# A change to a kernel

A Trainium2 kernel in Tile for eight cores. Each change is traced through the code before it is run; then its result is given, and at the end why.

## The reference

~~~python
import math
import jax, jax.numpy as jnp
from jax import lax
import numpy as np
D_MODEL = 1024
BATCH = 1
SEQ = 256
DEPTH = 2
N_MIXERS = 2
N_HEADS = 16
HEAD_DIM = D_MODEL // N_HEADS
D_ATTN = N_HEADS * HEAD_DIM
DILATED_GROUPS = ((128, 1), (512, 4), (2048, 16))
N_GROUPS = len(DILATED_GROUPS)
BLOCK = 128
D_FF = 7 * D_MODEL // 2
N_EXPERTS = 8
TOP_K = 2
RMS_EPS = 1e-6
kernel_name = 'hybrid_dilated_stickbreaking_moe'
def rmsnorm(x, g):
    xf = x.astype(jnp.float32)
    y = xf * lax.rsqrt(jnp.mean(xf * xf, axis=-1, keepdims=True) + RMS_EPS)
    return (y * g.astype(jnp.float32)).astype(x.dtype)
def alibi_slopes(n):
    return jnp.asarray(2.0 ** (-8.0 * np.arange(1, n + 1) / n), dtype=jnp.float32)
def dilated_window_branch(q, k, v, window, dilation, slopes):
    b, s, h, dh = q.shape
    span = window // dilation
    n_prev = -(-span // BLOCK)
    sub_len = s // dilation
    nb = -(-sub_len // BLOCK)
    sub_pad = nb * BLOCK
    def to_sub(t):
        t = t.reshape(b, sub_len, dilation, h, dh).transpose(0, 2, 1, 3, 4)
        t = jnp.pad(t, ((0, 0), (0, 0), (0, sub_pad - sub_len), (0, 0), (0, 0)))
        return t.reshape(b, dilation, nb, BLOCK, h, dh)
    def band(t):
        tp = jnp.pad(t, ((0, 0), (0, 0), (n_prev, 0), (0, 0), (0, 0), (0, 0)))
        return jnp.concatenate([tp[:, :, i:i + nb] for i in range(n_prev + 1)], axis=3)
    qb = to_sub(q)
    kband = band(to_sub(k))
    vband = band(to_sub(v)).astype(jnp.float32)
    nk = (n_prev + 1) * BLOCK
    a = jnp.arange(BLOCK)[:, None]
    m = jnp.arange(nk)[None, :]
    rel = n_prev * BLOCK + a - m
    kpos = (jnp.arange(nb) * BLOCK)[:, None, None] + (a - rel)[None]
    valid = ((rel >= 0) & (rel <= span))[None] & (kpos >= 0)
    bias = -slopes[:, None, None] * (rel * dilation).astype(jnp.float32)[None]
    scores = jnp.einsum('brnqhd,brnkhd->brnhqk', qb, kband,
                        preferred_element_type=jnp.float32) * (1.0 / math.sqrt(dh))
    scores = jnp.where(valid[None, None, :, None], scores + bias, -jnp.inf)
    s_max = jnp.max(scores, axis=-1, keepdims=True)
    p = jnp.exp(scores - s_max)
    z = jnp.sum(p, axis=-1)
    out = jnp.einsum('brnhqk,brnkhd->brnqhd', p, vband)
    z_q = z.transpose(0, 1, 2, 4, 3)
    out = out / z_q[..., None]
    lse = s_max[..., 0].transpose(0, 1, 2, 4, 3) + jnp.log(z_q)
    out = out.reshape(b, dilation, sub_pad, h, dh)[:, :, :sub_len]
    out = out.transpose(0, 2, 1, 3, 4).reshape(b, s, h, dh)
    lse = lse.reshape(b, dilation, sub_pad, h)[:, :, :sub_len]
    lse = lse.transpose(0, 2, 1, 3).reshape(b, s, h)
    return out, lse
def dilated_mixer(hn, w_in, w_out, slopes):
    b, s, _ = hn.shape
    proj = (hn @ w_in).reshape(b, s, N_GROUPS, 3, N_HEADS, HEAD_DIM)
    outs, lses = [], []
    for g, (window, dilation) in enumerate(DILATED_GROUPS):
        o, l = dilated_window_branch(proj[:, :, g, 0], proj[:, :, g, 1], proj[:, :, g, 2],
                                     window, dilation, slopes)
        outs.append(o)
        lses.append(l)
    wts = jax.nn.softmax(jnp.stack(lses, axis=0), axis=0)
    y = jnp.sum(wts[..., None] * jnp.stack(outs, axis=0), axis=0)
    return y.reshape(b, s, D_ATTN).astype(hn.dtype) @ w_out
def stick_breaking_mixer(hn, w_qkv, w_out):
    b, s, _ = hn.shape
    qkv = (hn @ w_qkv).reshape(b, s, 3, N_HEADS, HEAD_DIM)
    q, k, v = qkv[:, :, 0], qkv[:, :, 1], qkv[:, :, 2]
    scale = 1.0 / math.sqrt(HEAD_DIM)
    outs = []
    for blk in range(s // BLOCK):
        start = blk * BLOCK
        end = start + BLOCK
        z = jnp.einsum('bqhd,bkhd->bhqk', q[:, start:end], k[:, :end],
                       preferred_element_type=jnp.float32) * scale
        t_idx = start + jnp.arange(BLOCK)[:, None]
        s_idx = jnp.arange(end)[None, :]
        strict = s_idx < t_idx
        log_beta = jax.nn.log_sigmoid(z)
        log_1mb = jnp.where(strict, jax.nn.log_sigmoid(-z), 0.0)
        after = lax.cumsum(log_1mb, axis=3, reverse=True) - log_1mb
        att = jnp.where(strict, jnp.exp(log_beta + after), 0.0)
        outs.append(jnp.einsum('bhqk,bkhd->bqhd', att, v[:, :end].astype(jnp.float32)))
    y = jnp.concatenate(outs, axis=1)
    return y.reshape(b, s, D_ATTN).astype(hn.dtype) @ w_out
def swiglu(hn, w_gate_up, w_down):
    g, u = jnp.split(hn @ w_gate_up, 2, axis=-1)
    return (jax.nn.silu(g) * u) @ w_down
def moe_swiglu(hn, w_router, w_gate_up, w_down):
    logits = jnp.einsum('bsd,de->bse', hn, w_router, preferred_element_type=jnp.float32)
    top_val, top_idx = lax.top_k(logits, TOP_K)
    top_w = jax.nn.softmax(top_val, axis=-1)
    gates = jnp.sum(jax.nn.one_hot(top_idx, N_EXPERTS, dtype=jnp.float32) * top_w[..., None], axis=-2)
    y = jnp.zeros_like(hn)
    for e in range(N_EXPERTS):
        y = y + gates[..., e:e + 1].astype(hn.dtype) * swiglu(hn, w_gate_up[e], w_down[e])
    return y
def setup_float32(seed: int = 0) -> dict:
    key = jax.random.key(0)
    ks = jax.random.split(key, 14)
    n_a = (DEPTH + 1) // 2
    n_b = DEPTH // 2
    def w(k, shape, fan_in):
        return jax.random.normal(k, shape, jnp.float32) * (fan_in ** -0.5)
    return {
        'x': jax.random.normal(ks[0], (BATCH, SEQ, D_MODEL), jnp.float32),
        'mix_norm': 1.0 + 0.02 * jax.random.normal(ks[1], (DEPTH, D_MODEL), jnp.float32),
        'ffn_norm': 1.0 + 0.02 * jax.random.normal(ks[2], (DEPTH, D_MODEL), jnp.float32),
        'dil_w_in': w(ks[3], (n_a, D_MODEL, N_GROUPS * 3 * D_ATTN), D_MODEL),
        'dil_w_out': w(ks[4], (n_a, D_ATTN, D_MODEL), D_ATTN),
        'sb_w_qkv': w(ks[5], (n_b, D_MODEL, 3 * D_ATTN), D_MODEL),
        'sb_w_out': w(ks[6], (n_b, D_ATTN, D_MODEL), D_ATTN),
        'ffn_w_gate_up': w(ks[7], (n_a, D_MODEL, 2 * D_FF), D_MODEL),
        'ffn_w_down': w(ks[8], (n_a, D_FF, D_MODEL), D_FF),
        'moe_w_router': w(ks[9], (n_b, D_MODEL, N_EXPERTS), D_MODEL),
        'moe_w_gate_up': w(ks[10], (n_b, N_EXPERTS, D_MODEL, 2 * D_FF), D_MODEL),
        'moe_w_down': w(ks[11], (n_b, N_EXPERTS, D_FF, D_MODEL), D_FF),
        'final_norm': 1.0 + 0.02 * jax.random.normal(ks[12], (D_MODEL,), jnp.float32),
    }
def reference_float32(x, mix_norm, ffn_norm, dil_w_in, dil_w_out, sb_w_qkv, sb_w_out,
              ffn_w_gate_up, ffn_w_down, moe_w_router, moe_w_gate_up, moe_w_down, final_norm):
    slopes = alibi_slopes(N_HEADS)
    h = x
    for i in range(DEPTH):
        j = i // 2
        hn = rmsnorm(h, mix_norm[i])
        if i % N_MIXERS == 0:
            h = h + dilated_mixer(hn, dil_w_in[j], dil_w_out[j], slopes)
        else:
            h = h + stick_breaking_mixer(hn, sb_w_qkv[j], sb_w_out[j])
        hn = rmsnorm(h, ffn_norm[i])
        if i % 2 == 0:
            h = h + swiglu(hn, ffn_w_gate_up[j], ffn_w_down[j])
        else:
            h = h + moe_swiglu(hn, moe_w_router[j], moe_w_gate_up[j], moe_w_down[j])
    return rmsnorm(h, final_norm)
_drawn_inputs = setup_float32
def setup_float32(seed=0):
    import zlib
    import numpy as np
    out = dict(_drawn_inputs(seed))
    spreads = {}
    factors = {}
    for name, (base, spread) in spreads.items():
        noise = np.random.default_rng([zlib.crc32(name.encode()), seed]).standard_normal(out[name].shape)
        drawn = base * np.exp(spread * noise) if base else spread * noise
        out[name] = __import__('jax').numpy.asarray(drawn.astype(out[name].dtype))
    for name, factor in factors.items():
        out[name] = (out[name] * factor).astype(out[name].dtype)
    return out
def setup_inputs():
    return {k: jnp.asarray(v).astype(jnp.bfloat16) for k, v in setup_float32(0).items()}
def reference(**inputs):
    out = reference_float32(**{k: v.astype(jnp.float32) for k, v in inputs.items()})
    return jax.tree.map(lambda v: v.astype(jnp.bfloat16), out)
~~~

## The kernel

This version passes the check below. Parts that the changes do not touch are left out, as marked.

~~~python
import numpy as np
import ml_dtypes
from concourse import mybir
import concourse.bass as bass
BF = mybir.dt.bfloat16
F32 = mybir.dt.float32
I32 = mybir.dt.int32
AF = mybir.ActivationFunctionType
OP = mybir.AluOpType
AX = mybir.AxisListType
ALL = [list(range(8))]
NEG = -1e30
# ... lines 13 to 20 left out
        "ffn_w_down": (None, m, None),
    }
def _consts():
# ... lines 24 to 70 stand in the diff
            def __init__(self, m, nm):
                self.t = W.tile([128, 4096], BF, name=f"{nm}{m}", tag=f"wg{m}")
                self.o = 0
            def cut(self, shape, dt=BF):
                n = int(np.prod(shape[1:])) * (2 if dt == F32 else 1)
                ap = self.t[0:shape[0], self.o:self.o + n]
                self.o += n
                assert self.o <= 4096
                if dt == F32:
                    ap = ap.bitcast(F32)
                if len(shape) == 3:
                    ap = ap.rearrange("p (a b) -> p a b", a=shape[1])
                if len(shape) == 4:
                    ap = ap.rearrange("p (a b c) -> p a b c", a=shape[1], b=shape[2])
                return ap
        Z7, Z8, Z9, Z10, Z11, Z12, Z13 = (Region(m, "z") for m in range(7, 14))
        xt = Z7.cut([128, 2, 1024])
        rrow0 = Z7.cut([128, 256], F32)
        drow = Z7.cut([128, 2, 128])
        hnT = Z8.cut([128, 8, 256])
# ... lines 91 to 119 stand in the diff
        identF = idb[:, 0, :]
        slab0 = W.tile([128, 7, 1024], BF, name="slab0", tag="sl0")
        slab1 = W.tile([128, 2, 8, 448], BF, name="slab1", tag="sl1")
        slab2 = W.tile([128, 7, 1024], BF, name="slab2", tag="sl2")
        slab3 = W.tile([128, 7, 1024], BF, name="slab3", tag="sl3")
        def win(g, q):
            c = q * 3 + g
            sl = slab0[:, c, :] if c < 7 else slab2[:, c - 7, :]
# ... lines 128 to 138 left out
        def dma(**kw):
            return tc.keep_in_program_order(nc.sync.dma_start(**kw))
        def act_set(name):
            tc.keep_in_program_order(S.preload_act_table_set(name))
        LNEXP, SILU = "natural_log_exp_and_others", "silu_and_others"
        def adma(**kw):
            return tc.keep_in_program_order(nc.scalar.dma_start(**kw))
        dma(out=xt[:, 0, :], in_=x[0, 0:128, :])
# ... lines 147 to 153 stand in the diff
            dma(out=win(g, q), in_=w_in[0, :, bass.ds(pid * 128 + (g * 3072 + q * 1024), 128)].rearrange("(k p) c -> p k c", p=128))
        for g in range(3):
# ... lines 156 to 166 stand in the diff
        wgu = ins["ffn_w_gate_up"]
        for kh in range(2):
            for u in range(2):
# ... lines 170 to 188 stand in the diff
                wg[m] = W.tile([128, 2, 8, 256], BF, name=f"wg{m}", tag=f"wg{m}")
            return dma(out=wg[m][:, u, kh * 4:(kh + 1) * 4, :],
                       in_=mw[0, 0, kh * 512:(kh + 1) * 512, u * 3584 + m * 256:u * 3584 + (m + 1) * 256].rearrange("(k p) c -> p k c", p=128))
        for m in range(14):
            for u in range(2):
# ... lines 194 to 207 stand in the diff
                t, th = stream.pop(0)
                d = th()
                if first and after is not None:
# ... lines 211 to 229 stand in the diff
        yfin = P.tile([128, 256], BF, name="yfin")
        eps = P.tile([128, 1], F32, name="eps")
        G.memset(eps[:], EPS)
        sgs = [P.tile([128, 256], F32, name=f"msg{i}") for i in range(2)]
        for i in range(2):
            G.memset(sgs[i][:], 0.0)
        last = {}
        def rms_rstd(outt, ms):
            n = outt.shape[0]
            tmp = P.tile(list(outt.shape), F32, name="rtmp", tag="rtmp", bufs=2)
            last["ln"] = S.activation(tmp[:], ms, AF.Ln, bias=eps[0:n])
            last["rstd"] = S.activation(outt, tmp[:], AF.Exp, scale=-0.5)
        def owner_scale(ps, gi, out16):
            pv = ps.rearrange("p (f t) -> p f t", f=8)
            return V.tensor_tensor(out=out16.rearrange("p (f t) -> p f t", f=8), in0=pv,
                                   in1=gT[:, gi, :].unsqueeze(2).to_broadcast([128, 8, 32]), op=OP.mult)
        def owner_rstd(ps_pool, ps, rstd):
            pv = ps.rearrange("p (f t) -> p f t", f=8)
            sq = P.tile([128, 8, 32], BF, name="sqn", tag="sq")
# ... lines 249 to 261 stand in the diff
            evs = []
            for j in range(4):
                ps = ps_pool.tile([128, 512], F32, name="po", tag="mm")
# ... lines 265 to 273 left out
        with tc.psum_pool(name="pt", bufs=1) as PT:
# ... lines 275 to 277 left out
            for f in range(8):
                tp = PT.tile([128, 256], BF, name="tp", tag="tp", bufs=4)
# ... lines 280 to 296 left out
        with tc.collective(replica_groups=ALL, shared_outs=shared, sems=15) as cc:
            sems = list(cc.sems)
            def exchange_sum(j, pool):
                inc = cc.remote_dma_broadcast_einops(rs[:], part[:], remote_sem=sems[j], rearrange="R p S f -> S p R f")
# ... lines 301 to 307 left out
                inc = cc.remote_dma_broadcast_einops(dst, src, remote_sem=sems[j], repeat=pat, sizes=sizes)
                cc.wait_inc(sems[j], inc, acquire=[dst])
            with tc.psum_pool(name="pa", bufs=1) as PA:
# ... lines 311 to 318 stand in the diff
                        ps = PA.tile([128, 512], F32, name="qk", tag="mm", bufs=2)
                        for k in range(8):
                            T.matmul(ps[:, 0:256], win(g, q)[:, k, :], hnT[:, k, :], start=(k == 0), stop=(k == 7))
                        if q == 0:
                            V.scalar_tensor_tensor(out=qf[:, g, :], in0=ps[:, 0:256], scalar=0.125, in1=rrow0[:], op0=OP.mult, op1=OP.mult)
# ... lines 324 to 328 left out
                for half in range(2):
                    tp = PA.tile([128, 4, 128], BF, name="tpo", tag="mm", bufs=2)
# ... lines 331 to 346 left out
                for h in range(2):
                    s_ = sc[h]
                    nmx = P.tile([128, 2], F32, name=f"nmx{h}")
                    z = P.tile([128, 2], F32, name=f"z{h}")
                    rz = P.tile([128, 2], F32, name=f"rz{h}")
                    pr, dg = prs[h], dgs[h]
# ... lines 353 to 398 stand in the diff
                act_set(LNEXP)
                ps = (warm(PB, 7, **wk), exchange_sum(1, PB))[1]
                owner_scale(ps, 1, hn16[1][:])
                all_gather(5, ev[1][:], hn16[1][:], "R p f -> S p R f")
                owner_rstd(PB, ps, rown[1][:])
# ... lines 404 to 419 stand in the diff
                        hs = slice(h * 64, h * 64 + 64)
                        zt = PB.tile([128, 512], F32, name="zt", tag="zt", bufs=4)
                        T.matmul(zt[:, 0:128], ident, maskT, start=True, stop=False)
                        T.matmul(zt[:, 256:384], ident, maskT, start=False, stop=False)
                        T.matmul(zt[:, 0:128], kS[hs, 0:128], qS[hs, 0:128], start=False, stop=False)
# ... lines 425 to 427 left out
                for h in range(2):
# ... lines 429 to 432 left out
                    S.activation(sp[:], zm[:], AF.Ln, bias=1.0)
                    for w_ in (zx, sp):
                        T.matmul(lts[h][:, 0:256], ntri, w_[:, 0:256], start=False, stop=False)
                        T.matmul(lts[h][:, 128:256], none_, w_[:, 256:384], start=False, stop=False)
                        T.matmul(lts[h][:, 256:384], ntri, w_[:, 256:384], start=False, stop=(w_ is sp))
# ... lines 438 to 444 stand in the diff
                V.tensor_copy(vSt, vtp[:])
                yps = PB.tile([128, 512], F32, name="yps2", tag="mm")
                for h in range(2):
                    at = ats[h]
                    S.activation(at[:], lts[h][:, 0:384], AF.Exp)
                    hs = slice(h * 64, h * 64 + 64)
                    T.matmul(yps[hs, 0:256], vSt[:, 0, hs], at[:, 0:256], start=True, stop=False)
# ... lines 452 to 462 stand in the diff
                V.tensor_tensor(out=hg[:], in0=pv, in1=gT[:, 3, :].unsqueeze(2).to_broadcast([128, 8, 32]), op=OP.mult)
                hg16 = P.tile([128, 8, 32], BF, name="hg16", tag="hg16")
# ... lines 465 to 471 stand in the diff
                S.copy(lgs[:], lg[0:32, 0:9])
                all_gather(7, gall[:], lgs[:], "R (b t) e -> S (R t) b e", {"b": 2, "t": 16})
                for j in range(2):
                    tp = PB.tile([32, 512], BF, name="xtp", tag="mm")
# ... lines 476 to 482 left out
            with tc.psum_pool(name="pm", bufs=2) as PB:
                gus = [PB.tile([128, 2, 256], F32, name=f"mgu{i}", bufs=1) for i in range(4)]
# ... lines 485 to 502 left out
                ci = P.tile([1, 4], I32, name="ci")
# ... lines 504 to 509 left out
                for b in range(2):
                    V.tensor_scalar(out=Sel[:, b, :], in0=iota[:], scalar1=pos[:, b:b + 1], scalar2=sr[:, b:b + 1], op0=OP.is_equal, op1=OP.mult)
                td = P.tile([128, 2], F32, name="td")
                V.tensor_tensor(out=td[:], in0=top[:, :, 0], in1=top[:, :, 1], op=OP.subtract)
                V.tensor_tensor(out=td[:], in0=td[:], in1=rst[:], op=OP.mult)
                te = P.tile([128, 2], F32, name="te")
# ... lines 516 to 524 stand in the diff
                def dyn(ap, en, r=None):
                    return ap.shape_from_register((r or rN)[en])
                xe = ev[1]
                rN2 = {}
                for en in (ET.DVE, ET.Activation):
                    rN2[en] = engs[en].shape_register(2)
                    engs[en].move_shape([rN2[en]], [[(1, nN), (256, 2)]])
                for m in range(4):
# ... lines 533 to 538 left out
                    if m % 2 == 0:
                        V.tensor_copy(dyn(o, ET.DVE, rN2), dyn(ps[:], ET.DVE, rN2))
                    else:
                        S.activation(dyn(o, ET.Activation, rN2), dyn(ps[:], ET.Activation, rN2), AF.Copy)
# ... lines 543 to 549 stand in the diff
                V.tensor_scalar(out=ta[:], in0=te[:], scalar1=1.0, scalar2=None, op0=OP.add)
                tr = P.tile([128, 2], F32, name="tr")
                V.reciprocal(tr[:], ta[:])
                w2 = P.tile([128, 2], F32, name="w2")
                V.tensor_tensor(out=w2[:], in0=te[:], in1=tr[:], op=OP.mult)
# ... lines 555 to 562 left out
                SelT = P.tile([128, 2, 256], BF, name="SelT")
                hd = [ev[0][:, j, :] for j in range(8)]
                for j in range(28):
                    if j == 8:
                        Y2 = Region(2, "y")
                        hd += [Y2.cut([128, 256]) for _ in range(16)]
# ... lines 569 to 593 stand in the diff
                        for k in range(8):
                            T.matmul(dyn(gu[:, u, :], ET.PE), wt[:, u, k, (j % 2) * 128:(j % 2 + 1) * 128], dyn(xe[:, k, :], ET.PE), start=(k == 0), stop=(k == 7))
                    sg = sgs[j % 2]
                    S.activation(dyn(sg[:], ET.Activation), dyn(gu[:, 0, :], ET.Activation), AF.Silu)
# ... lines 598 to 636 stand in the diff
                    sem = sems[(3, 9, 12, 13)[m]]
                    inc = cc.remote_dma_broadcast_einops(rtok[:, :, fs], ptok[:, :, fs], remote_sem=sem,
                                                         rearrange="R (S t) b f -> S (R t) b f", sizes={"t": 16})
                    cc.wait_inc(sem, inc, acquire=[rtok[:, :, fs]])
                with tc.manual_schedule(engines={ET.PE}):
                    hp = PB.tile([128, 2, 128], F32, name="hp", tag="zt", bufs=2)
                    for f in range(8):
# ... lines 644 to 663 stand in the diff
                    for q in range(4):
                        for b in range(2):
                            T.matmul(hfin, qmat[:, b, 96 - 32 * q:224 - 32 * q], rtok[:, b, q * 256:(q + 1) * 256], start=False, stop=(q == 3 and b == 1))
                    sqf = P.tile([128, 256], BF, name="sqf", tag="sq")
                    ssf = P.tile([128, 1], F32, name="ssf")
                    S.activation(sqf[:], hfin, AF.Square, scale=1.0 / 32, accum_out=ssf[:])
                    ms = PB.tile([128, 512], F32, name="msf", tag="mm")
# ... lines 671 to 681 left out
~~~

## The check

Each version is built for the chip and then run in the instruction-level simulator with its race detector on. The run must end, and the outputs must be finite and agree with the reference within bounds. A version can fail by a data race, a semaphore race, a deadlock, NaN or inf, wrong values, a read of memory that it has not written, or a refusal by the build. The simulator fills memory that was never written with NaN and refuses most reads of bytes that still belong to an earlier tile. Tile gives a tile its slot at its first write; tiles of one tag take their slots in the order in which the code first writes them, while other ready work may be reordered; a deadlock over slots is found when the kernel is built.

## Change 1, to the kernel above

~~~diff
--- before.py
+++ after.py
@@ -24,47 +24,37 @@
     bf = ml_dtypes.bfloat16
     i = np.arange(128)
     ident = np.eye(128, dtype=np.float32)
-    maskT = np.where(i[:, None] < i[None, :], 0.0, NEG).astype(np.float32)
-    ntri = np.where(i[:, None] >= i[None, :], -1.0, 0.0).astype(np.float32)
-    none_ = -np.ones((128, 128), np.float32)
-    mean = np.full((128, 128), 1.0 / 1024, np.float32)
-    ones = np.ones((128, 128), np.float32)
     sut = np.where(i[:, None] < i[None, :], 1.0, 0.0).astype(np.float32)
-    blk = np.kron(np.ones((4, 4)), np.eye(32)).astype(np.float32)
-    cst = np.stack([ident, maskT, ntri, none_, mean, ones, sut, blk], 1).astype(bf)
-    sl = 2.0 ** (-8.0 * np.arange(1, 17) / 16)
-    mb = np.zeros((8, 128, 2, 2, 3, 128), np.float32)
+    cst = np.stack([ident, sut], 1).astype(bf)
+    mk = np.zeros((128, 2, 3, 128), np.float32)
     for o in range(2):
         rel = o * 128 + i[:, None] - i[None, :]
         for g, dil in enumerate((1, 4, 16)):
             ok = (rel >= 0) & (rel % dil == 0)
             if g == 0:
                 ok &= rel <= 128
-            for hd in range(16):
-                mb[hd // 2, :, hd % 2, o, g] = np.where(ok, -sl[hd] * rel, NEG)
-    mb = mb.reshape(8 * 128, 2 * 2 * 384).astype(bf)
+            mk[:, o, g] = np.where(ok, 0.0, NEG)
+    mk = mk.reshape(128, 768).astype(bf)
+    sl = 2.0 ** (-8.0 * np.arange(1, 17) / 16)
+    ab = (sl[:, None] * np.arange(256)[None, :]).astype(np.float32)
+    hi = ab.astype(bf)
+    lo = (ab - hi.astype(np.float32)).astype(bf)
+    al = np.stack([hi.reshape(8, 512), lo.reshape(8, 512)], 1).reshape(16, 512)
     onehot = np.zeros((8, 128, 8), np.float32)
     for e in range(8):
         onehot[e, :, e] = 1
     onehot = onehot.reshape(1024, 8)
-    qm = np.zeros((8, 16, 2, 224), np.float32)
-    for t in range(16):
-        for b in range(2):
-            qm[:, t, b, 96 + b * 16 + t] = 1
-    qm = qm.reshape(128, 2, 224).astype(bf)
-    iota = np.broadcast_to(np.arange(256, dtype=np.float32), (128, 256)).astype(bf)
-    return cst, mb, onehot, iota, qm
+    return cst, mk, al, onehot
 def kernel(tc, ins, outs):
     nc = tc.nc
     out = outs[0]
     V, S, T, G = nc.vector, nc.scalar, nc.tensor, nc.gpsimd
     ET = mybir.EngineType
-    cst_np, mb_np, oh_np, iota_np, qm_np = _consts()
+    cst_np, mk_np, al_np, oh_np = _consts()
     cst_d = nc.inline_tensor(cst_np)
-    mb_d = nc.inline_tensor(mb_np)
+    mk_d = nc.inline_tensor(mk_np)
+    al_d = nc.inline_tensor(al_np)
     oh_d = nc.inline_tensor(oh_np)
-    iota_d = nc.inline_tensor(iota_np)
-    qm_d = nc.inline_tensor(qm_np)
     with tc.sbuf_pool(name="w", bufs=1) as W, tc.sbuf_pool(name="s", bufs=1) as P:
         x = ins["x"]
         class Region:
@@ -91,29 +81,36 @@
         junk = Z8.cut([128, 1024])
         xo = Z8.cut([128, 1024])
         prs = [Z9.cut([128, 3, 384]) for _ in range(2)]
-        mb = Z9.cut([128, 2, 2, 384])
+        mb = Z9.cut([128, 2, 384])
+        al = Z9.cut([2, 2, 256])
         yT = Z9.cut([128, 256])
         pts = [Z10.cut([128, 3, 384]) for _ in range(2)]
         kT = Z10.cut([128, 3, 256])
-        dgs = [Z10.cut([128, 2, 128]) for _ in range(2)]
+        dgs = [Z10.cut([128, 2, 128], F32) for _ in range(2)]
         qf = Z13.cut([128, 3, 256])
         vt = Z13.cut([128, 2, 3, 128])
         qS = Z13.cut([128, 256])
         vSt = Z13.cut([128, 2, 128])
+        rrs = [Z13.cut([128, 256], F32) for _ in range(2)]
         kS, vS, yT2 = (Z13.cut([128, 256]) for _ in range(3))
+        onesF = Z9.cut([128, 64], F32)
         zms = [Z12.cut([128, 384], F32) for _ in range(2)]
         zxs, sps, ats = ([Z12.cut([128, 384]) for _ in range(2)] for _ in range(3))
         hid = Z11.cut([112, 4, 256])
         fsg = [Z11.cut([112, 256], F32) for _ in range(4)]
         fur = [Z11.cut([112, 256], F32) for _ in range(2)]
-        idt = P.tile([128, 128], BF, name="idt")
-        cst = P.tile([128, 7, 128], BF, name="cst")
+        idt = P.tile([128, 2, 128], BF, name="idt")
+        cst = P.tile([128, 5, 128], BF, name="cst")
         graw = P.tile([128, 128], BF, name="graw")
         graw2 = P.tile([128, 128], BF, name="graw2")
         oh = P.tile([128, 8], F32, name="oh")
         iota = P.tile([128, 256], BF, name="iota")
-        wr16 = P.tile([128, 8, 8], BF, name="wr16")
+        wr16 = Z7.cut([8, 1024])
+        wr = P.tile([128, 8, 8], F32, name="wr")
         qmat = P.tile([128, 2, 224], BF, name="qmat")
+        rep = P.tile([128, 32], F32, name="rep")
+        onef = P.tile([1, 128], F32, name="onef")
+        two = P.tile([2, 128], BF, name="two")
         idb = P.tile([128, 2, 128], F32, name="idb")
         gtok = P.tile([128, 256], BF, name="gtok")
         htok = P.tile([128, 256], F32, name="htok")
@@ -147,7 +144,7 @@
         dma(out=xt[:, 1, :], in_=x[0, 128:256, :])
         pid = nc.sync.partition_id()
         adma(out=graw[0:16, :], in_=ins["mix_norm"].rearrange("l (f p) -> (l f) p", p=128))
-        adma(out=idt[:], in_=cst_d[:, 0, :])
+        adma(out=idt[:], in_=cst_d[:, :, :])
         act_set(LNEXP)
         w_in = ins["dil_w_in"]
         def load_win(g, q):
@@ -156,11 +153,11 @@
             for q in range(2):
                 load_win(g, q)
             if g == 0:
-                dma(out=cst[:], in_=cst_d[:, 1:8, :])
                 dma(out=graw2[0:16, :], in_=ins["ffn_norm"].rearrange("l (f p) -> (l f) p", p=128))
                 dma(out=graw2[16:24, :], in_=ins["final_norm"].rearrange("(f p) -> f p", p=128))
                 dma(out=xo[0:32, :], in_=x[0, bass.ds(pid * 32, 32), :])
-        dma(out=mb[:], in_=mb_d[bass.ds(pid * 128, 128), :].rearrange("p (h o f) -> p h o f", h=2, o=2))
+        dma(out=mb[:], in_=mk_d[:, :].rearrange("p (o f) -> p o f", o=2))
+        dma(out=al, in_=al_d[bass.ds(pid * 2, 2), :].rearrange("p (h s) -> p h s", h=2))
         for g in range(3):
             load_win(g, 2)
         dma(out=wo, in_=ins["dil_w_out"][0, :, :])
@@ -170,19 +167,16 @@
                 dma(out=fgu[:, u, kh * 4:(kh + 1) * 4, :],
                     in_=wgu[0, kh * 512:(kh + 1) * 512, bass.ds(pid * 448 + u * 3584, 448)].rearrange("(k p) c -> p k c", p=128))
         dma(out=fd, in_=ins["ffn_w_down"][0, :, :].rearrange("(j p) f -> p j f", p=112))
+        dma(out=oh[:], in_=oh_d[bass.ds(pid * 128, 128), :])
+        dma(out=wr16, in_=ins["moe_w_router"][0, :, :].rearrange("(k p) e -> k (p e)", p=128))
+        for q in range(4):
+            dma(out=gtok[q * 32:(q + 1) * 32, :], in_=ins["final_norm"][q * 256:(q + 1) * 256].unsqueeze(0).to_broadcast([32, 256]))
         wq, mw, md = ins["sb_w_qkv"], ins["moe_w_gate_up"], ins["moe_w_down"]
         stream = []
         for q in (1, 0, 2):
             stream.append((1.46, lambda q=q: dma(
                 out=sqkv(q), in_=wq[0, :, bass.ds(pid * 128 + q * 1024, 128)].rearrange("(k p) c -> p k c", p=128))))
         stream.append((0.8, lambda: dma(out=so, in_=ins["sb_w_out"][0, :, :])))
-        stream.append((1.2, lambda: [
-            dma(out=oh[:], in_=oh_d[bass.ds(pid * 128, 128), :]),
-            dma(out=iota[:], in_=iota_d[:, :]),
-            dma(out=qmat[:], in_=qm_d[:, :, :]),
-            [dma(out=gtok[q * 32:(q + 1) * 32, :],
-                 in_=ins["final_norm"][q * 256:(q + 1) * 256].unsqueeze(0).to_broadcast([32, 256])) for q in range(4)],
-            dma(out=wr16[:], in_=ins["moe_w_router"][0, :, :].rearrange("(k p) e -> p k e", p=128))][0]))
         wg = {}
         def ld_wg(m, u, kh):
             if m not in wg:
@@ -194,14 +188,17 @@
                 for kh in range(2):
                     stream.append((0.8, lambda m=m, u=u, kh=kh: ld_wg(m, u, kh)))
         wd = {}
-        def ld_wd(m, kq):
+        def ld_wd(m, k0, kn):
             if m not in wd:
                 wd[m] = W.tile([128, 28, 256], BF, name=f"wd{m}", tag=f"sl{m}")
-            return dma(out=wd[m][:, kq * 7:(kq + 1) * 7, :],
-                       in_=md[0, 0, kq * 896:(kq + 1) * 896, m * 256:(m + 1) * 256].rearrange("(k p) c -> p k c", p=128))
+            return dma(out=wd[m][:, k0:k0 + kn, :],
+                       in_=md[0, 0, k0 * 128:(k0 + kn) * 128, m * 256:(m + 1) * 256].rearrange("(k p) c -> p k c", p=128))
+        KP = [[7, 7, 7, 7]] * 3 + [[7, 7, 6, 4, 2, 2]]
         for m in range(4):
-            for kq in range(4):
-                stream.append((1.4, lambda m=m, kq=kq: ld_wd(m, kq)))
+            k0 = 0
+            for kn in KP[m]:
+                stream.append((0.2 * kn, lambda m=m, k0=k0, kn=kn: ld_wd(m, k0, kn)))
+                k0 += kn
         def pump(us, after=None):
             first = True
             while stream and us > 0:
@@ -211,19 +208,28 @@
                     tc.add_manual_dep(d.ins, after.ins.name, SYNC)
                 first = False
                 us -= t
-        pump(2.9)
-        maskT, ntri, none_, mean, ones, sut, blk = (cst[:, j, :] for j in range(7))
-        ident = idt[:]
+        pump(4.0)
+        ntri, none_, mean, ones, maskT = (cst[:, j, :] for j in range(5))
+        ident, sut = idt[:, 0, :], idt[:, 1, :]
+        G.memset(ones, 1.0)
+        G.memset(none_, -1.0)
+        G.memset(mean, 1.0 / 1024)
+        G.memset(two[:], 1.0)
+        G.memset(onef[:], 1.0)
+        G.memset(onesF, 1.0)
+        G.iota(iota[:], [[1, 256]], base=0, channel_multiplier=0, allow_small_or_imprecise_dtypes=True)
+        G.memset(qmat[:], 0.0)
         G.tensor_copy(identF, ident)
-        G.tensor_copy(idb[:, 1, :], blk)
+        G.tensor_scalar(out=ntri, in0=sut, scalar1=1.0, scalar2=None, op0=OP.subtract)
+        G.tensor_scalar(out=maskT, in0=sut, scalar1=1.0, scalar2=-NEG, op0=OP.subtract, op1=OP.mult)
         hT = P.tile([128, 8, 32], F32, name="hT")
         gT = P.tile([128, 5, 8], F32, name="gT")
         ev = [P.tile([128, 8, 256], BF, name=f"ev{j}") for j in range(2)]
         rs = P.tile([128, 8, 256], BF, name="rs")
         part = P.tile([128, 8, 256], BF, name="part")
         hn16 = [P.tile([128, 256], BF, name=f"hn16_{j}") for j in range(2)]
-        rown = [P.tile([128, 32], F32, name=f"rown{j}") for j in range(2)]
-        rall = [P.tile([128, 8, 32], F32, name=f"rall{j}") for j in range(2)]
+        rown = [P.tile([1, 32], F32, name=f"rown{j}") for j in range(2)]
+        rall = [P.tile([1, 8, 32], F32, name=f"rall{j}") for j in range(2)]
         xtok = P.tile([32, 1024], BF, name="xtok")
         xall = ev[0][:].rearrange("p (b r) f -> p b (r f)", b=2)
         gall = P.tile([128, 2, 9], F32, name="gall")
@@ -249,13 +255,13 @@
             S.activation(sq[:], pv, AF.Square)
             ms = ps_pool.tile([128, 512], F32, name="msn", tag="mm")
             for f in range(8):
-                T.matmul(ms[:, 0:32], mean, sq[:, f, :], start=(f == 0), stop=(f == 7))
+                T.matmul(ms[0:1, 0:32], mean[:, 0:1], sq[:, f, :], start=(f == 0), stop=(f == 7))
             V.tensor_copy(hT[:], pv)
-            rms_rstd(rstd, ms[:, 0:32])
+            rms_rstd(rstd, ms[0:1, 0:32])
         def warm(pool, n, **kw):
             ps = pool.tile([128, 512], F32, name="warm", **kw)
             for _ in range(n):
-                tc.keep_in_program_order(T.matmul(ps[:], ident, cst[:, 3:7, :].rearrange("p a b -> p (a b)"), start=True, stop=True))
+                tc.keep_in_program_order(T.matmul(ps[:], ident, cst[:, 0:4, :].rearrange("p a b -> p (a b)"), start=True, stop=True))
         def evac(i, o, inn):
             return V.tensor_copy(o, inn) if i % 2 == 0 else S.copy(o, inn)
         def put_part(ps_pool, lhs, rhs, nk, part_t):
@@ -311,8 +317,10 @@
                 sc = []
                 for h in range(2):
                     s_ = PA.tile([128, 3, 512], F32, name="sc", tag="sc", bufs=2)
-                    for bank, o in enumerate((0, 1, 0)):
-                        T.matmul(s_[:, bank, 0:384], ident, mb[:, h, o, :], start=True, stop=False)
+                    for bank, (o, kb) in enumerate(((0, 0), (1, 0), (0, 1))):
+                        T.matmul(s_[:, bank, 0:384], ident, mb[:, o, :], start=True, stop=False)
+                        for g in range(3):
+                            T.matmul(s_[:, bank, g * 128:(g + 1) * 128], two[:], al[:, h, kb * 128:(kb + 1) * 128], start=False, stop=False)
                     sc.append(s_)
                 for g in range(3):
                     for q in range(2):
@@ -353,46 +361,65 @@
                     for j, bk in enumerate((slice(0, 1), slice(1, 3))):
                         V.tensor_reduce(out=nmx[:, j:j + 1], in_=s_[:, bk, 0:384], axis=AX.XY, op=OP.max, negate=True)
                         S.activation(pr[:, bk, :], s_[:, bk, 0:384], AF.Exp, bias=nmx[:, j:j + 1], accum_out=z[:, j:j + 1])
-                        V.reciprocal(rz[:, j:j + 1], z[:, j:j + 1])
-                        V.tensor_scalar(out=dg[:, j, :], in0=ident, scalar1=rz[:, j:j + 1], scalar2=None, op0=OP.mult)
-                    tp = PA.tile([128, 3, 512], F32, name="ptp", tag="sc", bufs=2)
+                    V.reciprocal(rz[:], z[:])
+                    for j in range(2):
+                        G.tensor_scalar(out=dg[:, j, :], in0=identF, scalar1=rz[:, j:j + 1], scalar2=None, op0=OP.mult)
+                    tp = PA.tile([128, 3, 1024], BF, name="ptp", tag="sc", bufs=2)
                     pt = pts[h]
                     for g in range(3):
                         for bank in range(3):
-                            T.matmul(tp[:, g, bank * 128:(bank + 1) * 128], pr[:, bank, g * 128:(g + 1) * 128],
-                                     dg[:, min(bank, 1), :], start=True, stop=True)
+                            T.transpose(tp[:, g, bank * 128:(bank + 1) * 128], pr[:, bank, g * 128:(g + 1) * 128], ident)
                         evac(g + h, pt[:, g, :], tp[:, g, 0:384])
+                rzp = PA.tile([128, 512], F32, name="rzp", tag="mm", bufs=2)
+                for h in range(2):
+                    T.matmul(rzp[h * 64:h * 64 + 64, 0:256], onesF, dgs[h].rearrange("p a b -> p (a b)"), start=True, stop=True)
+                S.copy(rrow0, rzp[:, 0:256])
                 yps = PA.tile([128, 512], F32, name="yps", tag="mm", bufs=2)
                 for h in range(2):
                     hs = slice(h * 64, h * 64 + 64)
                     for g in range(3):
                         T.matmul(yps[hs, 0:256], vt[:, 0, g, hs], pts[h][:, g, 0:256], start=(g == 0), stop=False)
                         T.matmul(yps[hs, 128:256], vt[:, 1, g, hs], pts[h][:, g, 256:384], start=False, stop=(g == 2))
-                V.tensor_copy(yT[:], yps[:, 0:256])
+                V.tensor_tensor(out=yT[:], in0=yps[:, 0:256], in1=rrow0, op=OP.mult)
             with tc.psum_pool(name="pb", bufs=3) as PB:
                 wk = dict(tag="warm", bufs=1)
                 e = put_part(PB, lambda k, f: wo[:, f * 128:(f + 1) * 128], lambda k: yT[:], 1, part[:])
-                pump(2.2, e[3])
+                pump(3.0, e[3])
                 ps = (warm(PB, 7, **wk), exchange_sum(0, PB))[1]
                 owner_scale(ps, 2, hn16[0][:])
                 all_gather(4, ev[0][:], hn16[0][:], "R p f -> S p R f")
                 owner_rstd(PB, ps, rown[0][:])
                 warm(PB, 7, **wk)
+                wps = PB.tile([128, 8, 8], BF, name="wps", tag="mm")
+                for i in range(8):
+                    T.transpose(wps[:, i, :], wr16.rearrange("k (p e) -> k e p", e=8)[:, i, :], ident[0:8, 0:8])
+                V.tensor_copy(wr[:], wps[:])
+                V.tensor_reduce(out=rep[:], in_=ident.rearrange("p (a t) -> p t a", a=4), axis=AX.X, op=OP.add)
+                V.tensor_copy(idb[:, 1, :].rearrange("p (a t) -> p a t", a=4), rep[:].unsqueeze(1).to_broadcast([128, 4, 32]))
+                V.tensor_reduce(out=rep[:, 0:16], in_=ident.rearrange("p (r t) -> p t r", r=8), axis=AX.X, op=OP.add)
+                for b in range(2):
+                    V.tensor_copy(qmat[:, b, 96 + b * 16:112 + b * 16], rep[:, 0:16])
                 act_set(SILU)
-                pump(12.9, last["rstd"])
+                pump(11.7, last["rstd"])
                 all_gather(10, rall[0][:], rown[0][:], "R p f -> S p R f")
-                rr = rall[0][:].rearrange("p r t -> p (r t)")
+                def spread(j):
+                    ps = PB.tile([128, 512], F32, name="rrp", tag="zt", bufs=4)
+                    T.matmul(ps[:, 0:256], onef[:], rall[j][:].rearrange("p r t -> p (r t)"), start=True, stop=True)
+                    S.copy(rrs[j], ps[:, 0:256])
+                    return rrs[j]
                 rhs0 = ev[0][:].rearrange("p r (f t) -> p f r t", f=8)
                 for j in range(4):
                     gu = PB.tile([112, 2, 256], F32, name="gu", tag="mm")
                     for u in range(2):
                         for k in range(8):
                             T.matmul(gu[:, u, :], fgu[:, u, k, j * 112:(j + 1) * 112], rhs0[:, k], start=(k == 0), stop=(k == 7))
+                    if j == 0:
+                        rr = spread(0)
                     sg = fsg[j]
                     ur = fur[j % 2]
-                    V.tensor_tensor(out=sg, in0=gu[:, 0, :], in1=rr[0:112], op=OP.mult)
+                    V.tensor_tensor(out=sg, in0=gu[:, 0, :], in1=rr[0:112, :], op=OP.mult)
                     S.activation(sg, sg, AF.Silu)
-                    V.tensor_tensor(out=ur, in0=gu[:, 1, :], in1=rr[0:112], op=OP.mult)
+                    V.tensor_tensor(out=ur, in0=gu[:, 1, :], in1=rr[0:112, :], op=OP.mult)
                     V.tensor_tensor(out=hid[:, j, :], in0=sg, in1=ur, op=OP.mult)
                 e = put_part(PB, lambda k, f: fd[:, k, f * 128:(f + 1) * 128], lambda k: hid[:, k, :], 4, part[:])
                 pump(2.2, e[3])
@@ -404,16 +431,17 @@
                 warm(PB, 7, **wk)
                 pump(12.0, last["rstd"])
                 all_gather(11, rall[1][:], rown[1][:], "R p f -> S p R f")
-                rr1 = rall[1][:].rearrange("p r t -> p (r t)")
                 rhs1 = ev[1][:].rearrange("p r (f t) -> p f r t", f=8)
                 for q in (1, 0):
                     ps = PB.tile([128, 512], F32, name="qk2", tag="mm")
                     for k in range(8):
                         T.matmul(ps[:, 0:256], sqkv(q)[:, k, :], rhs1[:, k], start=(k == 0), stop=(k == 7))
+                    if q == 1:
+                        rr1 = spread(1)
                     if q == 0:
-                        V.scalar_tensor_tensor(out=qS, in0=ps[:, 0:256], scalar=0.125, in1=rr1, op0=OP.mult, op1=OP.mult)
+                        V.scalar_tensor_tensor(out=qS, in0=ps[:, 0:256], scalar=0.125, in1=rr1[:], op0=OP.mult, op1=OP.mult)
                     else:
-                        V.tensor_tensor(out=kS, in0=ps[:, 0:256], in1=rr1, op=OP.mult)
+                        V.tensor_tensor(out=kS, in0=ps[:, 0:256], in1=rr1[:], op=OP.mult)
                 zts, lts = [], []
                 for rep in range(2):
                     for h in range(2):
@@ -438,7 +466,7 @@
                 ps = PB.tile([128, 512], F32, name="vps2", tag="mm")
                 for k in range(8):
                     T.matmul(ps[:, 0:256], sqkv(2)[:, k, :], rhs1[:, k], start=(k == 0), stop=(k == 7))
-                V.tensor_tensor(out=vS, in0=ps[:, 0:256], in1=rr1, op=OP.mult)
+                V.tensor_tensor(out=vS, in0=ps[:, 0:256], in1=rr1[:], op=OP.mult)
                 vtp = PB.tile([128, 2, 128], BF, name="vtp", tag="mm")
                 for b in range(2):
                     T.transpose(vtp[:, b, :], vS[:, b * 128:(b + 1) * 128], ident)
@@ -452,11 +480,9 @@
                     T.matmul(yps[hs, 128:256], vSt[:, 1, hs], at[:, 256:384], start=False, stop=True)
                 V.tensor_copy(yT2[:], yps[:, 0:256])
                 e = put_part(PB, lambda k, f: so[:, f * 128:(f + 1) * 128], lambda k: yT2[:], 1, part[:])
-                pump(3.0, e[3])
+                pump(4.6, e[3])
                 ps = (warm(PB, 7, **wk), exchange_sum(2, PB))[1]
                 pv = ps.rearrange("p (f t) -> p f t", f=8)
-                wr = P.tile([128, 8, 8], F32, name="wr")
-                V.tensor_copy(wr[:], wr16[:])
                 sq = P.tile([128, 8, 32], BF, name="sqr", tag="sq")
                 S.activation(sq[:], pv, AF.Square)
                 hg = P.tile([128, 8, 32], F32, name="hgr", tag="hg")
@@ -465,7 +491,7 @@
                 V.tensor_copy(hg16[:], hg[:])
                 lg = PB.tile([128, 512], F32, name="lg", tag="mm")
                 for f in range(8):
-                    T.matmul(lg[0:32, 0:8], hg[:, f, :], wr[:, f, :], start=(f == 0), stop=False)
+                    T.matmul(lg[0:32, 0:8], hg[:, f, :], wr[:, :, f], start=(f == 0), stop=False)
                 for f in range(8):
                     T.matmul(lg[0:32, 8:9], sq[:, f, :], mean[:, 0:1], start=False, stop=(f == 7))
                 lgs = P.tile([32, 9], F32, name="lgs")
@@ -516,9 +542,9 @@
                 S.activation(te[:], td[:], AF.Exp, scale=-1.0)
                 act_set(SILU)
                 engs = {ET.PE: T, ET.Activation: S, ET.DVE: V}
-                why = "the token count and the two extents derived from it are computed in 1..256"
+                why = "the token count and the extent derived from it are computed in 1..256"
                 nN = nc.values_load(ci[0:1, 0:1], engines=tuple(engs), min_val=1, max_val=256, skip_runtime_bounds_check_because=why)
-                rN, rF = {}, {}
+                rN, rT = {}, {}
                 for en, eng in engs.items():
                     rN[en] = eng.shape_register(0)
                     eng.move_shape([rN[en]], [[(1, nN)]])
@@ -543,7 +569,6 @@
                 big = P.tile([1, 1], F32, name="big")
                 V.tensor_scalar(out=big[:], in0=pps[0:1, 2:3], scalar1=128.0, scalar2=None, op0=OP.is_gt)
                 V.tensor_scalar(out=ci[:, 1:2], in0=big[:], scalar1=255.0, scalar2=1.0, op0=OP.mult, op1=OP.add)
-                V.tensor_scalar(out=ci[:, 2:3], in0=big[:], scalar1=127.0, scalar2=1.0, op0=OP.mult, op1=OP.add)
                 for i in range(4):
                     tc.keep_in_program_order(V.memset(gus[i][:, 1, :], 0.0))
                 ta = P.tile([128, 2], F32, name="ta")
@@ -569,25 +594,17 @@
                         Y3 = Region(3, "y")
                         hd += [Y3.cut([128, 256]) for _ in range(4)]
                         Y0 = Region(0, "y")
-                        yT8 = Y0.cut([128, 8, 256])
                         ye = Y0.cut([128, 2, 1024])
-                        G.memset(yT8, 0.0)
-                        G.memset(ye[:, 1, :], 0.0)
                     if j == 4:
                         for cb in range(2):
                             tp = PB.tile([128, 512], BF, name="stp", tag="zt", bufs=2)
                             for b in range(2):
                                 T.transpose(tp[:, b * 128:(b + 1) * 128], SelG[:, b, cb * 128:(cb + 1) * 128], ident)
                             V.tensor_copy(SelT[:, cb, :], tp[:, 0:256])
-                        nT = nc.values_load(ci[0:1, 1:2], engines=(ET.PE,), min_val=1, max_val=256, skip_runtime_bounds_check_because=why)
-                        nF = nc.values_load(ci[0:1, 2:3], engines=(ET.PE, ET.Activation), min_val=1, max_val=128, skip_runtime_bounds_check_because=why)
+                        nT = nc.values_load(ci[0:1, 1:2], engines=(ET.PE, ET.Activation), min_val=1, max_val=256, skip_runtime_bounds_check_because=why)
                         for en in (ET.PE, ET.Activation):
-                            rF[en] = engs[en].shape_register(1)
-                            engs[en].move_shape([rF[en]], [[(1, nF)]])
-                        rF2 = {ET.Activation: S.shape_register(3)}
-                        S.move_shape([rF2[ET.Activation]], [[(1, nF), (128, 2)]])
-                        rT = T.shape_register(2)
-                        T.move_shape([rT], [[(1, nT)]])
+                            rT[en] = engs[en].shape_register(1)
+                            engs[en].move_shape([rT[en]], [[(1, nT)]])
                     wt = wg[j // 2]
                     gu = gus[j % 4]
                     for u in range(2):
@@ -598,39 +615,27 @@
                     V.tensor_tensor(out=hd[j], in0=sg[:], in1=gu[:, 1, :], op=OP.mult)
                 ptok = part[:].rearrange("p (b r) f -> p b (r f)", b=2)
                 rtok = rs[:].rearrange("p (b r) f -> p b (r f)", b=2)
-                def turn2():
-                    turn(2)
-                    scatter(2)
-                    exchange(2)
                 def down(m, midway=None):
                     ps = PB.tile([128, 2, 256], F32, name="yd", tag="mm")
-                    for kq in range(4):
-                        if kq == 2 and midway is not None:
+                    k0 = 0
+                    for i, kn in enumerate(KP[m]):
+                        if i == 1 and midway is not None:
                             midway()
-                        if m >= 2:
-                            for _ in range(3):
-                                T.matmul(gus[3][:, 1, :], ident, SelT[:, 0, :], start=True, stop=True)
-                        for i in range(2):
-                            for k in range(kq * 7, kq * 7 + 7):
-                                T.matmul(dyn(ps[:, i, :], ET.PE), wd[m][:, k, i * 128:(i + 1) * 128], dyn(hd[k], ET.PE),
-                                         start=(k == 0 and i == 0), stop=(k == 27 and i == 1))
-                    V.tensor_copy(dyn(yT8[:, 2 * m:2 * m + 2, :], ET.DVE, rN2), dyn(ps[:], ET.DVE, rN2))
-                def turn(m):
-                    tp = PB.tile([128, 2, 2, 128], F32, name="ytp", tag="zt", bufs=2)
-                    for i in range(2):
-                        T.matmul(tp[:, 0, i, :], yT8[:, 2 * m + i, 0:128], ident, start=True, stop=True)
-                    for i in range(2):
-                        T.matmul(dyn(tp[:, 1, i, :], ET.PE, rF), yT8[:, 2 * m + i, 128:256], dyn(ident, ET.PE, rF), start=True, stop=True)
-                    y = ye[:, :, m * 256:(m + 1) * 256].rearrange("p c (i f) -> p c i f", i=2)
-                    S.copy(y[:, 0], tp[:, 0])
-                    S.activation(dyn(y[:, 1], ET.Activation, rF2), dyn(tp[:, 1], ET.Activation, rF2), AF.Copy)
+                        for k in range(k0, k0 + kn):
+                            T.matmul(ps[:, 0, :], hd[k][:, 0:128], wd[m][:, k, :], start=(k == 0), stop=False)
+                        for k in range(k0, k0 + kn):
+                            T.matmul(dyn(ps[:, 1, :], ET.PE, rT), hd[k][:, 128:256], dyn(wd[m][:, k, :], ET.PE, rT), start=False, stop=(k == 27))
+                        k0 += kn
+                    fs = slice(m * 256, m * 256 + 256)
+                    S.activation(dyn(ye[:, 1, fs], ET.Activation, rT), dyn(ps[:, 1, :], ET.Activation, rT), AF.Copy)
+                    V.tensor_copy(ye[:, 0, fs], ps[:, 0, :])
                 def scatter(m):
                     fs = slice(m * 256, m * 256 + 256)
                     for b in range(2):
                         ps = gus[b]
                         bs = slice(b * 128, b * 128 + 128)
                         T.matmul(ps[:, 0, :], SelT[:, 0, bs], ye[:, 0, fs], start=True, stop=False)
-                        T.matmul(ps[:, 0, :].shape_from_register(rT), SelT[:, 1, bs], ye[:, 1, fs].shape_from_register(rT), start=False, stop=True)
+                        T.matmul(dyn(ps[:, 0, :], ET.PE, rT), SelT[:, 1, bs], dyn(ye[:, 1, fs], ET.PE, rT), start=False, stop=True)
                         evac(b, ptok[:, b, fs], ps[:, 0, :])
                 def exchange(m):
                     fs = slice(m * 256, m * 256 + 256)
@@ -644,20 +649,15 @@
                         q = f // 2
                         T.matmul(hp[q * 32:(q + 1) * 32, f % 2, :], hT[:, f, :], identF, start=True, stop=True)
                     V.tensor_copy(htok[:].rearrange("p (a b) -> p a b", a=2), hp[:])
+                    def send(m):
+                        scatter(m)
+                        exchange(m)
                     down(0)
-                    down(1)
-                    turn(0)
-                    scatter(0)
-                    exchange(0)
-                    down(2)
-                    turn(1)
-                    scatter(1)
-                    exchange(1)
+                    down(1, lambda: send(0))
+                    down(2, lambda: send(1))
                     act_set(LNEXP)
-                    down(3, turn2)
-                    turn(3)
-                    scatter(3)
-                    exchange(3)
+                    down(3, lambda: send(2))
+                    send(3)
                     ps = PB.tile([128, 512], F32, name="fsum", tag="mm")
                     hfin = ps[:, 0:256]
                     T.matmul(hfin, identF, htok[:], start=True, stop=False)
~~~

### Trace

1. The hunks in order.
- `_consts`: constants shrink to `ident, sut`, a mask `mk`, an ALiBi row pair `al` and `oh`.
- Regions: Z9, Z10, Z13 and Z7 are recut; `dgs` becomes F32; `rrs`, `onesF` and `al` are new; `wr16` moves to Z7. New P tiles: `rep`, `onef`, `two`.
- Loads: `oh`, `wr16` and `gtok` leave `stream`; `wd[3]` loads in six parts (`KP`); pump sizes change.
- Setup: constants come from GpSimd memsets, `iota` and `tensor_scalar`.
- `rown` and `rall` shrink to one partition; `spread` broadcasts them through tag "zt".
- Attention: ALiBi through a K=2 matmul, transposes of unnormalised `pr`, normalisation by `rzp`.
- Router: `wr` takes the layout [p, e, k].
- MoE: `rF`, `rF2`, `yT8` and `turn` go; `down` writes `ye` directly under `rT`.

2. Do the recut regions hold 4096 elements? Z9: 2304+768+512+256+128 = 3968. Z10: 2304+768+2·512 = 4096, exactly full. Z13: 768+768+256+256+1024+768 = 3840. Z7, from the printed cuts: 2048+512+256+1024 = 3840. The assertion `self.o <= 4096` holds each time. The F32 cuts start at elements 3840, 3072 and 2048, so they are 4-byte aligned.

3. SBUF growth in P: cst −512, idt +256, wr16 −128, rep +128, onef +512, two +256, which is +512 bytes per partition. `wr` was already a P tile. Several P tiles stand in left-out lines, so no full total can be formed.

4. Are the generated constants equal to the old ones? `ntri` = sut−1 is 0 for i<j and −1 otherwise: same. `maskT` = (sut−1)·1e30: same. `rep` sums `ident` over a, giving p%32==t, and its four copies in `idb[:, 1, :]` equal the kron matrix. The second reduction gives p%16==t, placed at 96+16b+t as in the old `qm`; `G.memset(qmat[:], 0.0)` fills the rest. `iota` up to 255 is exact in bf16. The later `for rep in range(2)` rebinds the name only after the tile's last use.

5. ALiBi: rows 2·pid and 2·pid+1 of `al_d` are the high and low halves for heads 2·pid and 2·pid+1. The matmul adds slope·k where the old mask added −slope·(q−k). The difference slope·q is constant over a query's keys in all three groups, and the softmax is joint per query (max and `accum_out` span banks and groups), so it cancels. Banks 0, 1, 2 take kb 0, 0, 1, matching offsets 0, 1, 0. The mask matmul has `start=True` over columns 0:384; the three K=2 matmuls have `start=False`, and the Trainium skill's PSUM page says these add where the bit is set.

6. Normalisation: `tp` as [128, 3, 1024] BF is 6144 bytes, the same three banks as `sc`; 6+2 banks fill PSUM. Each transpose is 128 contiguous bf16 elements at a 256-byte offset, aligned and even, and nothing accumulates. `dg` is identF·rz on GpSimd, all in SBUF. Ones times diagonal gives rz[q] at column j·128+q on the 64 partitions of head h, and `yT` multiplies `yps` by it. The two heads' `start=True` matmuls touch different quadrants. `rrow0` is overwritten by `S.copy(rrow0, rzp[:, 0:256])` only after its earlier readers, an order Tile adds from the access history.

7. Single-partition rstd: `ms[0:1, 0:32]` from `mean[:, 0:1]`, and `eps[0:n]` with n=1. `spread` multiplies `onef` [1,128] by `rall` [1,256], giving [128,256]. Can "zt" with four slots block? The order is spread(0), spread(1), then four zt tiles; each spread tile is freed after its `S.copy`, which depends only on the gather. No cycle forms. Banks: mm 3 + warm 1 + zt 4 = 8. The gather's size handling is partly left out; the printed pattern "R p f -> S p R f" fits p=1.

8. Router: `wr16[k, p*8+e]`; transpose i reads [8,128] for expert i and writes `wps[:, i, :]` = [p, k]. Thus `wr[:, :, f]` is [p, e] for k=f, matching `hg[:, f, :]`. Identity [0:8, 0:8] has the right size, and each output is eight bf16 values at a 16-byte offset.

9. Can a sync-queue load wait for ever on a region? First pump 4.0 pops three qkv parts; 3.0 pops `so` and three wg parts; 11.7 pops 15, total 18; 2.2 pops 3, total 21; 12.0 pops 15 or 16, about 36; 4.6 pops 6, about 42. `wg[7]` (parts 28–31) first comes at the pump after the second `rstd`, while the last Z7 reader, the `wps` transposes, stands before the 11.7 pump. Part 42 is in `wg[10]`; `dgs` and `pts` were finished in the first attention. No later instruction on that queue feeds these readers. More parts are popped by this point than before and the total is 1.2 smaller, so the later pumps, left out, face less work.

10. `down`: `KP[3]` sums to 28, and `ld_wd` covers 0–6, 7–13, 14–19, 20–23, 24–25, 26–27. `ps` is one bank. Only k=0 of `ps[:, 0, :]` has `start=True`, clearing the bank's bits; the first `ps[:, 1, :]` matmul then overwrites and later ones add. For m=1, `send(0)` runs after seven k's, in banks `gus[0]` and `gus[1]`, so the open group is untouched; `ye` for m=0 was already written by `V.tensor_copy` and `S.activation`.

11. Are unwritten bytes read? `hd[j]` is written 256 wide; beyond N, `sgs` is zero from its memset and `gus[i][:, 1, :]` is zeroed, so hd is 0 there. `ye[:, 1, :]` has lost its memset. With nT=1 only column 0 of each slice is written, and `dyn(ye[:, 1, fs], ET.PE, rT)` reads only that column, which is 0. With nT=256 all columns are written and read. The removed clearing therefore has no reader. `ci[:, 2:3]` has no printed reader either.

12. Register indices: PE uses 0 and 1; Activation 0, 1, 2; DVE 0 and 2, with no clash. `yd` has two mm slots; `down(2)` takes the slot that both copies of `down(0)` release, and PE program order puts those copies' inputs earlier. The DVE and ScalarE reads of one `yd` bank are serialised by Tile's bank tracking. `Copy` stays available after `act_set(LNEXP)`, since the Trainium skill's ScalarE page puts copy in every table set.

13. Nothing found fails on the printed lines. The riskiest new access is the partial `ye[:, 1, fs]`, closed by the same `rT` extent on writer and reader. Remaining doubt lies in the one-partition gather and the tight, unseen SBUF total. The forecast is a pass.

Verdict before the run: it passes the check (chance of passing: 78 in 100).

### Result

The version passed the check.

## Why change 1 passed

A near version gave wrong values:

~~~text
AssertionError: relative error 2.219788e-02 > 2e-2
assert 0.02219788415118115 < 0.02
~~~

From that version to this one:

~~~diff
--- before.py
+++ after.py
@@ -87,5 +87,5 @@
         pts = [Z10.cut([128, 3, 384]) for _ in range(2)]
         kT = Z10.cut([128, 3, 256])
-        dgs = [Z10.cut([128, 2, 128]) for _ in range(2)]
+        dgs = [Z10.cut([128, 2, 128], F32) for _ in range(2)]
         qf = Z13.cut([128, 3, 256])
         vt = Z13.cut([128, 2, 3, 128])
@@ -94,4 +94,5 @@
         rrs = [Z13.cut([128, 256], F32) for _ in range(2)]
         kS, vS, yT2 = (Z13.cut([128, 256]) for _ in range(3))
+        onesF = Z9.cut([128, 64], F32)
         zms = [Z12.cut([128, 384], F32) for _ in range(2)]
         zxs, sps, ats = ([Z12.cut([128, 384]) for _ in range(2)] for _ in range(3))
@@ -216,4 +217,5 @@
         G.memset(two[:], 1.0)
         G.memset(onef[:], 1.0)
+        G.memset(onesF, 1.0)
         G.iota(iota[:], [[1, 256]], base=0, channel_multiplier=0, allow_small_or_imprecise_dtypes=True)
         G.memset(qmat[:], 0.0)
@@ -360,13 +362,17 @@
                         V.tensor_reduce(out=nmx[:, j:j + 1], in_=s_[:, bk, 0:384], axis=AX.XY, op=OP.max, negate=True)
                         S.activation(pr[:, bk, :], s_[:, bk, 0:384], AF.Exp, bias=nmx[:, j:j + 1], accum_out=z[:, j:j + 1])
-                        V.reciprocal(rz[:, j:j + 1], z[:, j:j + 1])
-                        V.tensor_scalar(out=dg[:, j, :], in0=ident, scalar1=rz[:, j:j + 1], scalar2=None, op0=OP.mult)
-                    tp = PA.tile([128, 3, 512], F32, name="ptp", tag="sc", bufs=2)
+                    V.reciprocal(rz[:], z[:])
+                    for j in range(2):
+                        G.tensor_scalar(out=dg[:, j, :], in0=identF, scalar1=rz[:, j:j + 1], scalar2=None, op0=OP.mult)
+                    tp = PA.tile([128, 3, 1024], BF, name="ptp", tag="sc", bufs=2)
                     pt = pts[h]
                     for g in range(3):
                         for bank in range(3):
-                            T.matmul(tp[:, g, bank * 128:(bank + 1) * 128], pr[:, bank, g * 128:(g + 1) * 128],
-                                     dg[:, min(bank, 1), :], start=True, stop=True)
+                            T.transpose(tp[:, g, bank * 128:(bank + 1) * 128], pr[:, bank, g * 128:(g + 1) * 128], ident)
                         evac(g + h, pt[:, g, :], tp[:, g, 0:384])
+                rzp = PA.tile([128, 512], F32, name="rzp", tag="mm", bufs=2)
+                for h in range(2):
+                    T.matmul(rzp[h * 64:h * 64 + 64, 0:256], onesF, dgs[h].rearrange("p a b -> p (a b)"), start=True, stop=True)
+                S.copy(rrow0, rzp[:, 0:256])
                 yps = PA.tile([128, 512], F32, name="yps", tag="mm", bufs=2)
                 for h in range(2):
@@ -375,5 +381,5 @@
                         T.matmul(yps[hs, 0:256], vt[:, 0, g, hs], pts[h][:, g, 0:256], start=(g == 0), stop=False)
                         T.matmul(yps[hs, 128:256], vt[:, 1, g, hs], pts[h][:, g, 256:384], start=False, stop=(g == 2))
-                V.tensor_copy(yT[:], yps[:, 0:256])
+                V.tensor_tensor(out=yT[:], in0=yps[:, 0:256], in1=rrow0, op=OP.mult)
             with tc.psum_pool(name="pb", bufs=3) as PB:
                 wk = dict(tag="warm", bufs=1)
~~~

The place most easily broken is numerical: normalising the first attention.

The near version computes `dg` in bf16 as `ident` times `rz`, so 1/z is rounded to bf16 once per query and head, a common factor over all its keys. It then multiplies `pr` by that diagonal and `evac` rounds the product to bf16 again in `pt`. Its run ended at 0.02219788 against 2e-2, finite but about 11% over.

This version cuts `dgs` as F32, scales `identF` by `rz`, moves `pr` through `T.transpose` unchanged, and sums the F32 diagonal with `onesF` into `rzp`. The factor meets the result only in `V.tensor_tensor(out=yT[:], in0=yps[:, 0:256], in1=rrow0, op=OP.mult)`, from F32 PSUM and F32 `rrow0`. Both roundings are gone; on the path of the weights only `pr` and the final `yT` are still rounded to bf16, as in both versions.

The rule is the check's bound, printed in the message; the dtypes come from the code. The kernel before the change has the same bf16 `dg` lines and passes, so these roundings alone do not exceed the bound. What protected it is most likely a different sum of rounding errors elsewhere; no printed run separates the terms. The other lines do not differ between the two runs, so the normalisation moves the error back under the bound.

On a chip. No chip run of this version is shown, and a pass in the simulator leaves that open.

The trace in hindsight. The forecast was right, but on structure: step 6 decided the normalisation by shapes, banks and quadrants, and no step weighed its roundings against the bound. Step 13 names `ye[:, 1, fs]` as riskiest, while the near run shows that the accuracy margin was the real risk.



Recounted: Z9 3968, Z10 4096, P growth 512 bytes, wg parts 18, 21, about 36 and about 42, and `KP[3]` sum 28 all hold.

The pass settles for the simulator the one-partition gather and the SBUF total, both left open in steps 3, 7 and 13. Steps 3, 7 and 9 rested partly on left-out lines.

To carry over. When a change moves a softmax normalisation, count the bf16 roundings on the path from `pr` and 1/z to the output and weigh them against the check's bound, besides checking shapes, banks and ordering.
